# A change to a kernel

A Trainium2 kernel in raw Bass. Each change is traced through the code before it is run; then its result is given, and at the end why.

## The inputs

From the reference program:

~~~python
D_MODEL = 2048
BATCH = 1
SEQ = 512
DEPTH = 1
DEC_BATCH = 8
DEC_SEQ = 8
PAST_LEN = 4096
PAGE_SIZE = 128
A_HEAD = 64
A_WIDTH = D_MODEL // 2
A_HEADS = A_WIDTH // A_HEAD
A_DECAY_LORA = 64
A_ICL_LORA = 64
A_GATE_LORA = 160
A_GN_EPS = 64e-5
B_HEADS = 8
B_QK_HEAD = (D_MODEL // 2) // B_HEADS
B_V_HEAD = 2 * B_QK_HEAD
B_QK_WIDTH = B_HEADS * B_QK_HEAD
B_V_WIDTH = B_HEADS * B_V_HEAD
RET_CHUNK = 128
ROT_BASE = 10000.0
N_KEYS = 128
N_EXPERTS = N_KEYS * N_KEYS
PEER_HEADS = 8
PEER_QDIM = 256
PEER_TOPK = 16
PEER_BLOCK = 128
NORM_EPS = 1e-6
SHIFT_W = 3 * A_WIDTH + A_DECAY_LORA + A_ICL_LORA + A_GATE_LORA
A_SPLITS = [A_WIDTH, 2 * A_WIDTH, 3 * A_WIDTH, 3 * A_WIDTH + A_DECAY_LORA,
            3 * A_WIDTH + A_DECAY_LORA + A_ICL_LORA]
IN_SPLITS = [SHIFT_W, SHIFT_W + B_QK_WIDTH, SHIFT_W + 2 * B_QK_WIDTH,
             SHIFT_W + 2 * B_QK_WIDTH + B_V_WIDTH, SHIFT_W + 2 * B_QK_WIDTH + 2 * B_V_WIDTH]
IN_W = IN_SPLITS[-1] + 2 * D_MODEL
def setup_inputs(seed: int = 0) -> dict:
    key = jax.random.key(seed)
    ks = jax.random.split(key, 32)
    def nrm(k, shape, scale):
        return jax.random.normal(k, shape, F32) * scale
    L = DEPTH
    return {
        'x_prompt': nrm(ks[0], (BATCH, SEQ, D_MODEL), 1.0),
        'x_sample': nrm(ks[1], (DEC_BATCH, DEC_SEQ, D_MODEL), 1.0),
        'state_shift': nrm(ks[2], (L, DEC_BATCH, SHIFT_W), 1.0),
        'state_wkv': nrm(ks[3], (L, DEC_BATCH, A_HEADS, A_HEAD, A_HEAD), 0.3),
        'state_ret': nrm(ks[4], (L, DEC_BATCH, B_HEADS, B_QK_HEAD, B_V_HEAD), 0.3),
        'norm1': 1.0 + nrm(ks[5], (L, D_MODEL), 0.02),
        'w_in': nrm(ks[6], (L, D_MODEL, IN_W), D_MODEL ** -0.5),
        'mu_shift': jax.random.uniform(ks[7], (L, SHIFT_W), F32),
        'w0': jax.random.uniform(ks[8], (L, A_WIDTH), F32, -4.0, 1.0),
        'w_w2': nrm(ks[9], (L, A_DECAY_LORA, A_WIDTH), 0.1 * A_DECAY_LORA ** -0.5),
        'a0': nrm(ks[10], (L, A_WIDTH), 0.1),
        'w_a2': nrm(ks[11], (L, A_ICL_LORA, A_WIDTH), 0.1 * A_ICL_LORA ** -0.5),
        'w_g2': nrm(ks[12], (L, A_GATE_LORA, A_WIDTH), A_GATE_LORA ** -0.5),
        'k_k': 0.85 + nrm(ks[13], (L, A_WIDTH), 0.05),
        'k_a': 1.0 + nrm(ks[14], (L, A_WIDTH), 0.05),
        'r_k': nrm(ks[15], (L, A_WIDTH), 0.1),
        'lnx_w': 1.0 + nrm(ks[16], (L, A_WIDTH), 0.02),
        'lnx_b': nrm(ks[17], (L, A_WIDTH), 0.02),
        'w_pa': nrm(ks[18], (L, A_WIDTH, D_MODEL), A_WIDTH ** -0.5),
        'w_pb': nrm(ks[19], (L, B_V_WIDTH, D_MODEL), B_V_WIDTH ** -0.5),
        'w_out': nrm(ks[20], (L, D_MODEL, D_MODEL), D_MODEL ** -0.5),
        'norm2': 1.0 + nrm(ks[21], (L, D_MODEL), 0.02),
        'peer_wq': nrm(ks[22], (L, D_MODEL, PEER_HEADS * PEER_QDIM), D_MODEL ** -0.5),
        'peer_keys': nrm(ks[23], (L, PEER_HEADS, 2, N_KEYS, PEER_QDIM // 2), (PEER_QDIM // 2) ** -0.5),
        'peer_u': nrm(ks[24], (L, N_EXPERTS, D_MODEL), D_MODEL ** -0.5),
        'peer_v': nrm(ks[25], (L, N_EXPERTS, D_MODEL), PEER_HEADS ** -0.5),
        'norm_f': 1.0 + nrm(ks[26], (D_MODEL,), 0.02),
    }
def setup_inputs(seed=0):
    import zlib
    import numpy as np
    out = dict(_drawn_inputs(seed))
    spreads = {}
    factors = {'w_w2': 6.602, 'lnx_w': 10.471, 'lnx_b': 10.995, 'norm_f': 24.264, 'norm2': 9.109}
    for name, (base, spread) in spreads.items():
        noise = np.random.default_rng([zlib.crc32(name.encode()), seed]).standard_normal(out[name].shape)
        drawn = base * np.exp(spread * noise) if base else spread * noise
        out[name] = jnp.asarray(drawn.astype(out[name].dtype))
    for name, factor in factors.items():
        out[name] = (out[name] * factor).astype(out[name].dtype)
    return out
~~~

## The kernel

This version passes the check below. Parts that the changes do not touch are left out, as marked.

~~~python
from contextlib import ExitStack
import numpy as np
import concourse.bass as bass
from concourse import mybir
F32 = mybir.dt.float32
F32R = mybir.dt.float32r
U32 = mybir.dt.uint32
ALU = mybir.AluOpType
ACT = mybir.ActivationFunctionType
AX = mybir.AxisListType
P = 128
D = 2048
DC = D // P
TP = 512
NSEQ, LSEQ = 8, 8
TS = NSEQ * LSEQ
T = TP + TS
HT = T // 2
HEAD = 64
PAIRS = 8
C = 64
NCH = T // C
GRP = 3
PAST = 4096
PH = 8
NK = 128
TOPK = 16
NTT = -(-T // P)
LEAST = -3.0e38
TC = 48
LORA = 288
# ... lines 32 to 40 left out
class Steps:
    def __init__(self, sem, names):
        self.sem, self.names, self.n = sem, {x: k + 1 for k, x in enumerate(names)}, len(names)
# ... lines 44 to 50 left out
    def step(self, name):
        assert self.names[name] == self.told % self.n + 1, (name, self.told)
        self.told += 1
# ... lines 54 to 67 stand in the diff
    return ap.rearrange("p (a b) -> p a b", a=2)
def project(pe, out, weight, act, k=DC):
    for c in range(k):
        for h in range(2):
            last = pe.matmul(out[:, h, :], weight[:, c, :], act[:, c, h * HT:(h + 1) * HT],
                             start=(c == 0), stop=(c == k - 1))
    return last
def project3(pe, out, wh, wl, ah, al, k=DC):
# ... lines 76 to 86 left out
def low(dve, out, whole, high):
    return dve.tensor_tensor(out, whole, high.bitcast(F32), ALU.subtract)
def norm_stage(nc, K, tag, src, dst, gain, load=None, store=None, parts=None):
    with ExitStack() as ctx:
        ld = [ctx.enter_context(nc.semaphore(tag + f"_loaded{q}")) for q in range(4)]
        sq = ctx.enter_context(nc.semaphore(tag + "_squared"))
        ss = ctx.enter_context(nc.semaphore(tag + "_summed"))
        ms = ctx.enter_context(nc.semaphore(tag + "_mean"))
        rs = ctx.enter_context(nc.semaphore(tag + "_rstd"))
        dn = ctx.enter_context(nc.semaphore(tag + "_normed"))
        st = ctx.enter_context(nc.semaphore(tag + "_stored"))
        hi = ctx.enter_context(nc.semaphore(tag + "_high"))
# ... lines 99 to 143 left out
def inverse_plan():
    return [
# ... lines 146 to 158 left out
        ("Z", "J", "B", "Z", None, None),
    ]
def rwkv_stage(nc, K, a):
    with ExitStack() as ctx:
        def sb(name, shape):
# ... lines 164 to 172 stand in the diff
        par = sb("par", [P, PAIRS, 10])
        lmu = sb("lmu", [P, 3])
# ... lines 175 to 183 left out
        zx = sb("zx", [P, 3, 1 + TP + NSEQ * (LSEQ + 1)])
        dif = sb("dif", [P, T])
        rs, ks, vs = sb("rs", [P, T]), sb("ks", [P, T]), sb("vs", [P, T])
        lo0, lo1, lo2 = sb("lo0", [P, T]), sb("lo1", [P, T]), sb("lo2", [32, T])
        kk, ksq, cs, cse = sb("kk", [P, T]), sb("ksq", [P, T]), sb("cs", [P, T]), sb("cse", [P, T])
        sg, at, winc, gg = sb("sg", [P, T]), sb("at", [P, T]), sb("winc", [P, T]), sb("gg", [P, T])
        kf, bb, rk = sb("kf", [P, T]), sb("bb", [P, T]), sg
# ... lines 191 to 203 stand in the diff
        so = sb("so", [P, NSEQ, HEAD])
        gm, gv = sb("gm", [P, NCH]), sb("gv", [P, NCH])
        oo = sb("oo", [P, T])
# ... lines 207 to 212 stand in the diff
        plan = inverse_plan()
        by_vector = ("F2", "D2", "DT")
        products = [(n, g) for n in range(len(plan)) for g in range(len(groups))]
        def label(n, g):
            return f"{g}_{plan[n][0]}"
# ... lines 218 to 221 left out
        chain = [f"{x}{c}" for c in range(NCH - 1) for x in "RUSY"]
        pe_s = Steps(sem("tensor"), ["w", "a", "g", "ss", "bon"] + [f"x{c}" for c in range(NCH)] + inv + chain
                     + ["sR", "s8", "sY", "sU", "sV", "sS", "yT"])
        v_s = Steps(sem("vector"), ["sh_r", "sh_k", "ksq", "sh_v", "cse", "max", "rp", "b", "pq", "bv"]
# ... lines 226 to 228 left out
        a_s = Steps(sem("scalar"), ["sg", "at", "gg", "rkk", "exp"]
                    + [f"tv{c}" for c in range(NCH)] + to_act
                    + [f"Y{c}" for c in range(NCH - 1)] + ["rstd"])
        p_s = Steps(sem("pool"), ["kp"])
        made, copied, gate_out = sem("tile_made"), sem("tile_copied"), sem("gate_stored")
        rows_in, rows_out = Steps(sem("rows_in"), "rkv"), Steps(sem("rows_out"), "rkv")
        stream = Stream(PAIRS, "rkv")
# ... lines 236 to 261 stand in the diff
        padz = sem("zeroed")
        Z = [K.ps[:, 0:2, 0:HT], K.ps[:, 2:4, 0:HT]]
        X = [K.ps[:, 4 + b, :] for b in range(4)]
        W, A = K.ps[:, 4:6, 0:HT], K.ps[:, 6:8, 0:HT]
# ... lines 266 to 268 left out
        def evacuate(act, z, src, n=P):
            cur, _, scur, _ = views(z, n)
            act.copy(cur[:, 0:HT], src[0:n, 0, :])
            act.copy(cur[:, HT:TP], src[0:n, 1, 0:TP - HT])
            return act.copy(scur, src[0:n, 1, TP - HT:HT].rearrange("p (b l) -> p b l", b=NSEQ))
# ... lines 274 to 291 left out
            return pool.tensor_copy(s[:, :, 0], shin[0:n, t, :])
        CONSTS = 16 * (7 + 2 * 6)
# ... lines 294 to 300 stand in the diff
            for h, r in enumerate(ROWS2):
                own = slice(C * h, C * h + C)
                sp.dma_start(medge[r, 0, 1, :], a["c_moff"][r, own]).then_inc(consts, 16)
# ... lines 304 to 329 stand in the diff
                    low_weights(i + 1)
                for t in range(per):
                    n = stream.first[i] + t
                    if t == per - 1 and i < PAIRS - 1:
                        sp.wait_ge(v_s.sem, v_s.of(i, "sS"))
# ... lines 335 to 337 left out
                    if x == "g":
                        sp.wait_ge(copied, n + 1)
                        sp.dma_start(K.gate_raw[j], gbuf[:, :]).then_inc(gate_out, 16)
            sp.wait_ge(gate_out, 16 * stream.gates)
        @block.gpsimd
        def _(pool):
# ... lines 344 to 349 left out
            pool.drain().then_inc(padz, 1)
            pool.wait_ge(consts, CONSTS)
            for t, n in ((0, P), (1, P), (2, 32)):
                if t == 2:
                    pool.wait_ge(lsh, 1)
# ... lines 355 to 364 stand in the diff
                for t, x in enumerate("rkv"):
                    pool.wait_ge(v_s.sem, v_s.of(i, "sh_" + x, 1))
                    first_rows(pool, zx[:, t, :], 3 * i + t).then_inc(rows_in.step(x), 1)
                    pool.drain()
                for t, x in enumerate("rkv"):
                    pool.wait_ge(copied, number(x, i) + 1)
                    last_rows(pool, zx[:, t, :], 3 * i + t).then_inc(rows_out.step(x), 1)
                    pool.drain()
            pool.wait_ge(lsh, 3)
            rows(0)
            for i in range(PAIRS):
                pool.wait_ge(v_s.sem, v_s.of(i, "rp"))
                pool.wait_ge(a_s.sem, a_s.of(i, "exp"))
                pool.tensor_tensor(kf[:, :], kf[:, :], cs[:, :], ALU.mult).then_inc(p_s.step("kp"), 1)
# ... lines 379 to 403 stand in the diff
                    act.wait_ge(v_s.sem, v_s.of(j, "sh_" + x, 1))
                    act.wait_ge(rows_out.sem, rows_out.of(j, x, 1))
                    evacuate(act, zx[:, "rkv".index(x), :], Z[n % 2]).then_inc(copied, 1)
# ... lines 407 to 419 stand in the diff
                act.wait_ge(pe_s.sem, pe_s.of(i, "a"))
                act.activation(halves(at[:, :]), A, ACT.Sigmoid, bias=par[:, i, 4:5]).then_inc(a_s.step("at"), 1)
                act.wait_ge(pe_s.sem, pe_s.of(i, "g"))
                act.wait_ge(v_s.sem, v_s.of(i, "oa", 1))
                act.copy(halves(gg[:, :]), W).then_inc(a_s.step("gg"), 1)
# ... lines 425 to 431 left out
                act.activation(cs[:, :], cs[:, :], ACT.Exp, scale=DECAY).then_inc(a_s.step("exp"), 1)
# ... lines 433 to 455 left out
                act.activation(gv[:, :], gv[:, :], ACT.Exp, scale=-0.5).then_inc(a_s.step("rstd"), 1)
# ... lines 457 to 465 left out
            act.wait_ge(shst, 16)
            act.wait_ge(stored, 48 * PAIRS + 48)
# ... lines 468 to 496 stand in the diff
                for h in range(2):
                    tt = slice(h * HT, (h + 1) * HT)
                    last = pe.matmul(W[:, h, :], low2[0:64, 0:P], lo0[0:64, tt], start=True, stop=True)
                last.then_inc(pe_s.step("w"), 1)
            def both(out, lhs, rhs, start=True, stop=True):
# ... lines 502 to 508 stand in the diff
            for i in range(PAIRS):
                fill(i, "w")
                pe.wait_ge(v_s.sem, v_s.of(i, "oa", 1))
                for h in range(2):
                    tt = slice(h * HT, (h + 1) * HT)
# ... lines 514 to 516 left out
                pe.wait_ge(a_s.sem, a_s.of(i, "sg"))
# ... lines 518 to 615 left out
                pe.wait_ge(v_s.sem, v_s.of(i, "sU"))
                both(X[1][:, 0:HEAD], xm[:, c, 1, :], uu[:, :], stop=False)
                both(X[1][:, 0:HEAD], xm[:, c, 3, :], v, start=False).then_inc(pe_s.step("sV"), 1)
# ... lines 619 to 621 left out
                both(X[0], k, cse[:, 0:NSEQ * HEAD], start=False).then_inc(pe_s.step("sS"), 1)
                fill(i, "sS")
                pe.wait_ge(v_s.sem, v_s.of(i, "yn"))
                for c in range(NCH):
                    last = both(X[2 + c // 5][:, C * (c % 5):C * (c % 5) + C], yn[:, c, :], eye[:, :])
                last.then_inc(pe_s.step("yT"), 1)
                if i < PAIRS - 1:
                    decay_rows(i + 1)
# ... lines 630 to 638 stand in the diff
            dve.wait_ge(padz, 1)
            eye3 = eye[:, :].unsqueeze(1)
            for i in range(PAIRS):
                def shifted(x, slot, mu, out):
                    dve.wait_ge(copied, number(x, i) + 1)
                    dve.wait_ge(rows_in.sem, rows_in.of(i, x))
# ... lines 645 to 656 stand in the diff
                dve.tensor_tensor(cse[:, :], cs[:, :], sg[:, :], ALU.subtract).then_inc(v_s.step("cse"), 1)
                dve.drain()
                dve.wait_ge(pe_s.sem, pe_s.of(i, "ss"))
                dve.tensor_scalar(halves(rk[:, :]), A, 1e-24, None, ALU.max).then_inc(v_s.step("max"), 1)
                dve.drain()
                dve.wait_ge(a_s.sem, a_s.of(i, "at"))
# ... lines 663 to 678 left out
                dve.tensor_tensor(pq[:, :, 1, :], by_chunk(rs), by_chunk(winc), ALU.mult).then_inc(v_s.step("pq"), 1)
                dve.wait_ge(pe_s.sem, pe_s.of(i, "bon"))
                dve.tensor_tensor(halves(ksq[:, :]), W, halves(vs[:, :]), ALU.mult).then_inc(v_s.step("bv"), 1)
                dve.drain()
                for c in range(NCH):
                    kind = c // (NCH - 1)
                    x = X[c % 2][:, 0:5 * C].rearrange("p (a b) -> p a b", a=5)
                    dve.wait_ge(pe_s.sem, pe_s.of(i, f"x{c}"))
                    dve.tensor_tensor(edge[:, c, :, :], x[:, 0:2, :], medge[:, kind, :, :], ALU.mult)
# ... lines 688 to 694 stand in the diff
                    name, _, _, to, plus, minus = plan[n]
                    s = slice(GRP * g, GRP * g + GRP)
                    src = X[j % 4][:, 0:GRP * C].rearrange("p (a b) -> p a b", a=GRP)
# ... lines 698 to 707 left out
                    elif name in by_vector:
                        dve.wait_ge(pe_s.sem, pe_s.of(i, label(n, g)))
                        dve.tensor_copy(mats[to][:, s, :], src).then_inc(v_s.step(label(n, g)), 1)
                dve.drain()
                dve.wait_ge(stored, 48 * i + 48)
                for c in range(NCH - 1):
# ... lines 714 to 719 left out
                    dve.wait_ge(pe_s.sem, pe_s.of(i, f"S{c}"))
                    end = C * c + C - 1
# ... lines 722 to 727 stand in the diff
                    dve.drain()
                    return dve.tensor_reduce(out, big[:, :, :].rearrange("p b v -> p v b"), AX.X, ALU.add)
# ... lines 730 to 733 left out
                dve.scalar_tensor_tensor(out=rn[:, :], in0=X[1][:, 0:HEAD], scalar=-1.0, in1=r1,
                                         op0=ALU.mult, op1=ALU.subtract).then_inc(v_s.step("s8"), 1)
                dve.drain()
                dve.wait_ge(pe_s.sem, pe_s.of(i, "sY"))
                own_rows(X[2], y1).then_inc(v_s.step("sY"), 1)
                dve.drain()
                dve.wait_ge(pe_s.sem, pe_s.of(i, "sU"))
                dve.tensor_copy(uu[:, :], X[3][:, 0:HEAD]).then_inc(v_s.step("sU"), 1)
# ... lines 742 to 746 left out
                dve.wait_ge(pe_s.sem, pe_s.of(i, "sV"))
                dve.tensor_tensor(yy[:, NCH - 1, :], X[1][:, 0:HEAD], y1, ALU.add).then_inc(v_s.step("sV"), 1)
# ... lines 749 to 762 left out
                dve.tensor_scalar(gv[:, :], gv[:, :], 1.0 / HEAD, GN_EPS, ALU.mult, ALU.add).then_inc(v_s.step("var"), 1)
                dve.wait_ge(pe_s.sem, pe_s.of(i, "sS"))
                last_w = winc[:, TP + LSEQ - 1:T:LSEQ].unsqueeze(2).broadcast_to([P, NSEQ, HEAD])
                dve.tensor_tensor(so[:, :, :], X[0].rearrange("p (b v) -> p b v", b=NSEQ), s0[:, :, :], ALU.add)
                dve.drain()
# ... lines 768 to 774 stand in the diff
                for b, lo, hi in ((0, 0, 5 * C), (1, 5 * C, T)):
                    dve.tensor_scalar(kk[:, lo:hi], X[2 + b][:, 0:hi - lo], par[:, i, 8:9], par[:, i, 9:10],
                                      ALU.mult, ALU.add)
                dve.drain()
                dve.tensor_tensor(kk[:, :], kk[:, :], ksq[:, :], ALU.add)
                dve.drain()
                dve.tensor_tensor(oo[:, :], kk[:, :], gg[:, :], ALU.mult).then_inc(v_s.step("oa"), 1)
                dve.drain()
# ... lines 783 to 788 stand in the diff
        def sem(name):
            return ctx.enter_context(nc.semaphore("ret_" + name))
        TILES = ["q", "k", "v0", "v1", "g0", "g1"]
        FILL = 4
        NT = NRC + 1
        raw = sb("w", [P, 2, DC, P])
        wh, wl = sb("wh", [P, 2, DC, P], F32R), sb("wl", [P, 2, DC, P], F32R)
# ... lines 796 to 814 left out
        tiles = [(x, 0) for x in TILES[:4]]
# ... lines 816 to 828 left out
        starts, ends, total = {}, {}, 0
# ... lines 830 to 834 left out
        def ended(i, x):
            return [4 + len(TILES) * i + t for t in ends[x]]
        pe_s = Steps(sem("tensor"), ["swq", "swk", "t0", "t1", "t2"]
                     + [f"s{c}" for c in range(NT)] + [x for c in range(NRC) for x in (f"o{c}", f"R{c}")]
                     + [f"o{NRC}"] + [f"RS{p}" for p in range(4)] + ["ss"])
        v_s = Steps(sem("vector"), ["q", "k"] + [f"s{c}" for c in range(NT)]
# ... lines 841 to 847 stand in the diff
        Z = [K.ps[:, 2 * n:2 * n + 2, 0:HT] for n in range(2)]
        X = [K.ps[:, 4 + b, :] for b in range(4)]
        XX = [K.ps[:, 4 + 2 * b:6 + 2 * b, 0:HT] for b in range(2)]
        def chunk(c):
            return slice(RC * c, RC * c + (RC if c < NRC else TS))
        block = ctx.enter_context(nc.Block())
        @block.sync
        def _(sp):
            def load(n):
                if n < len(tiles):
                    x, j = tiles[n]
                    if x == "G":
                        src = a["w_ga"][j] if j < DC else a["w_gb"][j - DC]
                    else:
                        src = a["w_ret"][j, TILES.index(x)]
                    if n >= 2:
                        sp.wait_ge(split_l, n - 1)
                    sp.dma_start(raw[:, n % 2, :, :], src).then_inc(w_in[n % 2], 16)
# ... lines 866 to 882 left out
            for i in range(HB):
                for t in range(len(TILES)):
# ... lines 885 to 890 left out
                    if tiles[n][0] == "G":
                        sp.wait_ge(copied, n + 1)
                        sp.dma_start(K.gate_raw[tiles[n][1]], gbuf[:, :]).then_inc(gate_out, 16)
            sp.wait_ge(gate_out, 16 * FILL)
        @block.tensor
        def _(pe):
            pe_s.ahead(pe)
            def pieces(lo, hi):
                for m in range(lo, hi):
                    n, c = m // DC, m % DC
                    z, w, v = Z[n % 2], wh[:, n % 2, c, :], wl[:, n % 2, c, :]
                    if c == 0:
# ... lines 903 to 910 stand in the diff
                        pe.matmul(z[:, h, :], w, K.low[:, c, t], start=False, stop=False)
                    for h in range(2):
                        t = slice(h * HT, (h + 1) * HT)
                        last = pe.matmul(z[:, h, :], v, K.high[:, c, t], start=False, stop=(c == DC - 1))
                    if c == DC - 1:
                        last.then_inc(made, 1)
# ... lines 917 to 994 left out
        def _(act):
# ... lines 996 to 1003 left out
            def tile_out(n):
# ... lines 1005 to 1016 left out
                elif x in ("g0", "g1"):
                    act.wait_ge(v_s.sem, v_s.of(j, "ob", 1))
                    last = act.activation(halves(gate[:, int(x[1]), :]), z, ACT.Silu)
                else:
                    act.wait_ge(gate_out, 16 * (j - K.gates_made + FILL))
# ... lines 1022 to 1029 stand in the diff
                part(n + 2)
            def head(i):
                def finished(x):
# ... lines 1033 to 1067 left out
        def _(dve):
            v_s.ahead(dve)
            def part(n):
                if n < len(tiles):
# ... lines 1072 to 1080 stand in the diff
            def head(i):
                own = head_constants(i)
# ... lines 1083 to 1134 left out
                dve.wait_ge(pe_s.sem, pe_s.of(i, "ss"))
# ... lines 1136 to 1147 left out
def merge_a_stage(nc, K, a, m):
    with ExitStack() as ctx:
        def sb(name, shape, dt=F32):
            return ctx.enter_context(nc.sbuf_tensor("ma_" + name, shape, dt))
        def sem(name):
            return ctx.enter_context(nc.semaphore("ma_" + name))
# ... lines 1154 to 1159 left out
        before = {x: [sum(y == x for y, _ in units[:u]) for u in range(len(units) + 1)] for x in "gp"}
        K.gb_raw = K.gate_raw[DC:2 * DC]
        oh, oa = sb("oa_high", [P, PAIRS, T], F32R), sb("oa", [P, PAIRS, T])
        ol = overlaid(nc, "ma_oa_low", [P, PAIRS, T])
        raw, high, lows = (sb(n, [P, 2, DC, P], dt) for n, dt in (("w", F32), ("high", F32R), ("low", F32R)))
        ga, gb = sb("ga", [P, 2, T]), sb("gb", [P, 2, T])
        Z = [K.ps[:, 2 * n:2 * n + 2, 0:HT] for n in range(4)]
        w_in, ga_in = [sem("w_in0"), sem("w_in1")], [sem("ga_in0"), sem("ga_in1")]
        oa_in, oa_high, oa_split = sem("oa_in"), sem("oa_high"), sem("oa_split")
        split_h, split_l, made = sem("weights_high"), sem("weights_low"), sem("made")
        opened, merged, copied, stored = sem("gate_opened"), sem("merged"), sem("gate_copied"), sem("gate_stored")
        block = ctx.enter_context(nc.Block())
        @block.sync
        def _(sp):
            def load(u):
                x, j = units[u]
                if x == "p":
                    src = a["w_pa"][j]
                else:
                    src = a["w_ga"][j] if j < DC else a["w_gb"][j - DC]
                if u >= 2:
                    sp.wait_ge(split_l, u - 1)
                sp.dma_start(raw[:, u % 2, 0:deep[x], :], src).then_inc(w_in[u % 2], 16)
# ... lines 1183 to 1260 left out
class Pairs:
    def __init__(self, nc, ctx, tag, a_names, v_names):
        def sb(name, dt=F32):
            return ctx.enter_context(nc.sbuf_tensor(tag + name, [P, 2, DC, P], dt))
        def sem(name):
            return ctx.enter_context(nc.semaphore(tag + name))
        self.raw, self.high, self.low = sb("w"), sb("w_high", F32R), sb("w_low", F32R)
        self.pe_s = Steps(sem("tensor"), ["0", "1"])
        self.a_s, self.v_s = Steps(sem("scalar"), a_names), Steps(sem("vector"), v_names)
        self.wt, self.first = [sem("w_in0"), sem("w_in1")], sem("first_parts")
# ... lines 1271 to 1275 left out
def merge_b_stage(nc, K, a, m, m_low, oh, m_high):
    with ExitStack() as ctx:
        def sem(name):
            return ctx.enter_context(nc.semaphore("mb_" + name))
# ... lines 1280 to 1282 left out
        W = Pairs(nc, ctx, "mb_", ["s0", "h0", "r0", "s1", "h1", "r1"], ["m0", "l0", "r0", "m1", "l1", "r1"])
        pe_s, a_s, v_s = W.pe_s, W.a_s, W.v_s
        gates, loaded = [sem("gate_in0"), sem("gate_in1")], [sem(f"ob_in{q}") for q in range(4)]
        Z = [K.ps[:, 2 * u:2 * u + 2, 0:HT] for u in range(2)]
# ... lines 1287 to 1334 left out
        def _(dve):
# ... lines 1336 to 1344 left out
            def body(i, last):
                for u in range(2):
                    total = m[:, 2 * i + u, :]
# ... lines 1348 to 1361 left out
def out_stage(nc, K, a, m_high, m_low, x1):
    K.x1_sb = x1
    with ExitStack() as ctx:
        W = Pairs(nc, ctx, "out_", ["h0", "h1"], ["0", "l0", "1", "l1"])
        pe_s, a_s, v_s = W.pe_s, W.a_s, W.v_s
        loaded = ctx.enter_context(nc.semaphore("out_x_in"))
        Z = [K.ps[:, 2 * u:2 * u + 2, 0:HT] for u in range(2)]
# ... lines 1369 to 1418 left out
def route_stage(nc, K, a, top_v, top_i):
    with ExitStack() as ctx:
        def sb(name, shape, dt=F32):
            return ctx.enter_context(nc.sbuf_tensor("rt_" + name, shape, dt))
        def sem(name):
            return ctx.enter_context(nc.semaphore("rt_" + name))
        w = sb("w", [P, DC, P])
        wh, wl = sb("wh", [P, 2, DC, P], F32R), sb("wl", [P, 2, DC, P], F32R)
# ... lines 1427 to 1434 left out
        wt, loaded, zeroed, first = sem("w"), sem("keys_in"), sem("zeroed"), sem("first_parts")
        saved = sem("x1_saved")
        K.x1 = nc.dram_tensor("x1_kept", (P, DC, T), F32, kind="Internal").ap()
        K.h = nc.dram_tensor("h_kept", (ROWS, P, T), F32, kind="Internal").ap()
# ... lines 1439 to 1536 left out
    K.top = top_v, top_i
def gates_stage(nc, K, a, slots):
# ... lines 1539 to 1543 left out
    with ExitStack() as ctx:
        def sem(name):
            return ctx.enter_context(nc.semaphore("ah_" + name))
        def sb(name, shape, dt=F32):
            return ctx.enter_context(nc.sbuf_tensor("ah_" + name, shape, dt))
# ... lines 1549 to 1554 left out
        total = sb("total", [P, PH])
# ... lines 1556 to 1575 left out
        Z = [K.ps[:, 2 * n:2 * n + 2, 0:HT] for n in range(2)]
# ... lines 1577 to 1757 left out
def experts_stage(nc, K, a, x1):
    R, HD, W = 4, DC // 2, 512
    HALVES = 2 * ROWS // R
    FULL = TP // P
    with ExitStack() as ctx:
        def sb(name, shape, dt=F32):
            return ctx.enter_context(nc.sbuf_tensor("va_" + name, shape, dt))
        def sem(name):
            return ctx.enter_context(nc.semaphore("va_" + name))
# ... lines 1767 to 1780 left out
        made, added, x_in, s_in = sem("made"), sem("added"), sem("x1_in"), sem("sel_in")
        zeroed, turned, summed = sem("zeroed"), sem("turned"), sem("summed")
        OUTS_HALF = 2 * NTT
        Z = [K.ps[:, n, :] for n in range(8)]
# ... lines 1785 to 1832 left out
        def _(pe):
            pe.sem_inc(made, OUTS_HALF)
            def half(i, k, left):
# ... lines 1836 to 1840 left out
                for o, bank, m, w in outputs(k):
                    pe.wait_ge(added, OUTS_HALF * n + o + 1)
                    for j in range(R):
                        high, lows = (vh[:, k % 2, j, W * w:W * w + W], vl[:, k % 2, j, W * w:W * w + W])
# ... lines 1845 to 2021 left out
def build(nc, a):
    K = Kit()
    with ExitStack() as ctx:
        K.ps = ctx.enter_context(nc.psum_tensor("ps", [P, 8, 512], F32))
        K.ones = ctx.enter_context(nc.sbuf_tensor("ones", [P, P], F32))
        K.ident = ctx.enter_context(nc.sbuf_tensor("ident", [P, P], F32))
        K.half30 = ctx.enter_context(nc.sbuf_tensor("half30", [P, 1], F32))
        K.hn = ctx.enter_context(nc.sbuf_tensor("hn", [P, DC, T], F32))
        K.low, m_high, K.hh = (overlaid(nc, n, [P, DC, T]) for n in ("hn_low", "m_high", "hn2_high"))
        K.oa = nc.dram_tensor("oa", (PAIRS, P, T), F32, kind="Internal").ap()
        K.ob = nc.dram_tensor("ob", (HB, P, 2, T), F32, kind="Internal").ap()
# ... lines 2033 to 2045 left out
        with nc.sbuf_tensor("x1a", [P, DC, T], F32) as xt:
# ... lines 2047 to 2049 left out
        K.high, ob_high = (overlaid(nc, n, [P, DC, T]) for n in ("hn_high", "ob_high"))
        K.gb = nc.dram_tensor("gb", (DC, P, T), F32, kind="Internal").ap()
        ret_stage(nc, K, a)
        g2 = ctx.enter_context(nc.sbuf_tensor("g2", [P, 2, DC], F32))
        with nc.sbuf_tensor("m", [P, DC, T], F32) as m:
# ... lines 2055 to 2065 left out
        K.gates = nc.dram_tensor("gates", (P, T // TC, ROWS, TC), F32, kind="Internal").ap()
        with nc.sbuf_tensor("hn2_low", [P, DC, T], F32R) as K.hl:
            with nc.sbuf_tensor("hn2", [P, DC, T], F32) as hn2:
                norm_stage(nc, K, "n2", x1, hn2, g2[:, 0, :], parts=(K.hh, K.hl))
            with nc.sbuf_tensor("slots", [P, 3, NTT * P], F32) as slots:
                with (nc.sbuf_tensor("top_v", [P, NTT, 2 * PH, TOPK], F32) as top_v,
                      nc.sbuf_tensor("top_i", [P, NTT, 2 * PH, TOPK], F32) as top_i):
# ... lines 2073 to 2076 left out
        with nc.sbuf_tensor("y_sb", [P, DC, T], F32) as y:
            norm_stage(nc, K, "nf", x1, y, g2[:, 1, :], store=a["y"])
def kernel(**inputs):
# ... lines 2080 to 2084 left out
    a.update({n: nc.dram_tensor(n, s, F32, kind="ExternalOutput").ap() for n, s in OUTS.items()})
# ... lines 2086 to 2089 left out
    rkv = sh[:, :3 * PAIRS].reshape(P, PAIRS, 3, 1 + NSEQ).transpose(3, 2, 1, 0).reshape(1 + NSEQ, 3 * PAIRS * P)
# ... lines 2091 to 2097 left out
~~~

## The check

Each version is built for the chip and then run in the instruction-level simulator with its race detector on. The run must end, and the outputs must be finite and agree with the reference within bounds. A version can fail by a data race, a semaphore race, a deadlock, NaN or inf, wrong values, a read of memory that it has not written, or a refusal by the build. The simulator fills memory that was never written with NaN and refuses most reads of bytes that still belong to an earlier tile.

## Change 1, to the kernel above

~~~diff
--- before.py
+++ after.py
@@ -54,14 +54,14 @@
         return self.sem
 class Stream:
     def __init__(self, pairs, per_pair):
-        self.tiles = [(x, 0) for x in "rkv"]
+        self.tiles = [("l", n) for n in range(3)] + [(x, 0) for x in "rkv"]
         gate = 0
         for i in range(pairs):
             for x in (per_pair if i < pairs - 1 else "g" * len(per_pair)):
                 self.tiles.append((x, gate if x == "g" else i + 1))
                 gate += x == "g"
         self.gates = gate
-        self.first = [3 + len(per_pair) * i for i in range(pairs + 1)]
+        self.first = [6 + len(per_pair) * i for i in range(pairs + 1)]
     def number(self, x, i):
         return self.tiles.index((x, i))
 def halves(ap):
@@ -164,9 +164,10 @@
             return ctx.enter_context(nc.sbuf_tensor("rwkv_" + name, shape, F32))
         def sem(name):
             return ctx.enter_context(nc.semaphore("rwkv_" + name))
-        ring = sb("weights", [P, 3, DC, P])
-        lora_w = ring[:, :, :, :].rearrange("p a b c -> p (a b c)")[:, 0:DC * LORA]\
-            .rearrange("p (c n) -> p c n", c=DC)
+        K.hn_high = ctx.enter_context(nc.sbuf_tensor("rwkv_hn_high", [P, DC, T], F32R))
+        K.hn_high_at = nc.sbuf_base - 4 * DC * T
+        raw = sb("w", [P, DC, P])
+        wh, wl = (ctx.enter_context(nc.sbuf_tensor("rwkv_" + n, [P, 2, DC, P], F32R)) for n in ("wh", "wl"))
         low2 = sb("low2", [P, 2 * P])
         low3 = sb("low3", [32, P])
         s0 = sb("s0", [P, NSEQ, HEAD])
@@ -191,13 +192,10 @@
         pq = sb("pq", [P, NCH, 2, C])
         xm = sb("xm", [P, NCH, 4, C])
         edge = sb("edge", [P, NCH, 2, C])
-        ilow = sb("ilow", [P, NCH, C])
         tok = sb("tok", [P, NCH, 3, C])
-        zz = sb("zz", [P, NCH, C])
-        mats = {x: sb("m" + x, [P, NCH, C]) for x in "ABEGHJL"}
         st = sb("st", [P, 2, HEAD])
         rn, uu = sb("rn", [P, HEAD]), sb("uu", [P, HEAD])
-        yy, yn = sb("yy", [P, NCH, HEAD]), sb("yn", [P, NCH, HEAD])
+        yy = sb("yy", [P, NCH, HEAD])
         big = um = cs[:, 0:NSEQ * HEAD].rearrange("p (b v) -> p b v", b=NSEQ)
         vm = cse[:, 0:NSEQ * HEAD].rearrange("p (b v) -> p b v", b=NSEQ)
         r1, y1 = kk[:, 0:HEAD], kk[:, HEAD:2 * HEAD]
@@ -207,6 +205,8 @@
         ROWS2 = [slice(HEAD * h, HEAD * h + HEAD) for h in range(2)]
         def by_chunk(x):
             return x[:, :].rearrange("p (c t) -> p c t", c=NCH)
+        ilow, zz, yn = by_chunk(kf), by_chunk(bb), by_chunk(vs)
+        mats = {x: by_chunk(y) for x, y in zip("ABEGHJL", (rs, ks, kk, at, sg, cs, cse))}
         def part(x, c):
             return x[:, C * c:C * c + C]
         groups = [range(g * GRP, (g + 1) * GRP) for g in range(NCH // GRP)]
@@ -236,26 +236,23 @@
         tiles, number, per = stream.tiles, stream.number, 3
         K.gates_made = stream.gates
         K.gate_raw = nc.dram_tensor("gate_raw", (2 * DC, P, T), F32, kind="Internal").ap()
-        after = {"w": 5, "a": 3, "g": 3, "ss": 10, "bon": 13, "x": 2, "sY": 3, "sU": 3, "sV": 1, "sS": 15}
-        after.update({x[0]: 1 for x in plan})
-        after.update({x: 1 for x in chain if x[0] != "Y"})
+        after = {"w": 2, "a": 2, "g": 2, "ss": 5, "bon": 7, "x": 1, "f4": 1, "e2": 1, "sY": 1, "sU": 2, "sS": 8}
+        after.update({x: 1 for x in chain if x[0] in "RU"})
         points = ["w", "a", "g", "ss", "bon", "x"] + [x[0] for x in plan] + chain + ["sY", "sU", "sV", "sS"]
         ends, starts, total = {}, {}, 0
         for x in points:
             starts[x] = total
             total += after.get(x, 0)
-            ends[x] = [m // 32 for m in range(starts[x], total) if m % 32 == 31]
-        assert total == 32 * per, total
-        assert ends["sS"] == [per - 1]
+            ends[x] = [m // DC for m in range(starts[x], total) if m % DC == DC - 1]
+        assert total == DC * per, total
+        assert ends["bon"] == [0] and ends["U5"] + ends["R5"] == [1] and ends["sS"] == [2]
         consts = sem("consts")
-        lw = sem("lora_weights")
-        wt = [sem(f"tile_in{n}") for n in range(3)]
+        w_in, split_h, split_l = sem("tile_in"), sem("tile_high"), [sem("tile_low0"), sem("tile_low1")]
+        hn_h, hn_l = sem("hn_high"), sem("hn_low")
         small, state_in = sem("small_weights"), sem("state_in")
         stored = sem("stored")
         shst = sem("shift_stored")
-        lz = sem("lora_projected")
         lin = sem("lora_shift_in")
-        lev = sem("lora_evacuated")
         lsh = sem("lora_shifted")
         ldn = sem("lora_done")
         lout = sem("lora_shift_out")
@@ -294,7 +291,21 @@
         block = ctx.enter_context(nc.Block())
         @block.sync
         def _(sp):
-            sp.dma_start(lora_w, a["w_lora"]).then_inc(lw, 16)
+            def load(n):
+                if n < len(tiles):
+                    x, j = tiles[n]
+                    if n:
+                        sp.wait_ge(split_l[(n - 1) % 2], (n - 1) // 2 + 1)
+                    if x == "l":
+                        m = min(LORA - P * j, P)
+                        sp.dma_start(raw[:, :, 0:m], a["w_lora"][:, :, P * j:P * j + m]).then_inc(w_in, 16)
+                    else:
+                        if x == "g":
+                            src = a["w_ga"][j] if j < DC else a["w_gb"][j - DC]
+                        else:
+                            src = a["w_rkv"][j, "rkv".index(x)]
+                        sp.dma_start(raw[:, :, :], src).then_inc(w_in, 16)
+            load(0)
             for dst, src in ((par, "w_par"), (lmu, "lora_mu"), (shin, "shift_in"), (one0, "c_one0"),
                              (mseq, "c_mseq"), (blk, "c_blk"), (eye, "c_sel")):
                 sp.dma_start(dst[:], a[src]).then_inc(consts, 16)
@@ -304,26 +315,15 @@
                 sp.dma_start(medge[r, :, 0, :], a["c_mlow"][r, :, own]).then_inc(consts, 16)
                 for n, src in enumerate((0, 2, 1, 3)):
                     sp.dma_start(mask[r, :, n, :], a["c_mask"][r, :, src, own]).then_inc(consts, 16)
-            def load(n):
-                if n < len(tiles):
-                    x, j = tiles[n]
-                    if n >= 3:
-                        sp.wait_ge(made, n - 2)
-                    if x == "g":
-                        src = a["w_ga"][j] if j < DC else a["w_gb"][j - DC]
-                    else:
-                        src = a["w_rkv"][j, "rkv".index(x)]
-                    sp.dma_start(ring[:, n % 3, :, :], src).then_inc(wt[n % 3], 16)
             def low_weights(i):
                 sp.dma_start(low2[:, :], a["w_low2"][i]).then_inc(small, 16)
                 sp.dma_start(low3[:, :], a["w_low3"][i]).then_inc(small, 16)
-            sp.wait_ge(lz, 3)
-            for n in range(3):
+            for n in range(1, 4):
                 load(n)
             low_weights(0)
             sp.dma_start(s0[:, :, :], a["wkv_in"][0]).then_inc(state_in, 16)
-            for n in range(3):
-                load(n + 3)
+            for n in range(4, 9):
+                load(n)
             for i in range(PAIRS):
                 if i < PAIRS - 1:
                     sp.wait_ge(pe_s.sem, pe_s.of(i, "g"))
@@ -355,10 +355,10 @@
                 first_rows(pool, zx[:, t % 2, :], PAIRS * 3 + t, n).then_inc(lin, 1)
                 pool.drain()
                 if t == 1:
-                    pool.wait_ge(lev, 1)
+                    pool.wait_ge(copied, 1)
                     last_rows(pool, zx[:, 0, :], PAIRS * 3, P).then_inc(lout, 1)
             for t, n in ((1, P), (2, 32)):
-                pool.wait_ge(lev, t + 1)
+                pool.wait_ge(copied, t + 1)
                 last_rows(pool, zx[:, t % 2, :], PAIRS * 3 + t, n).then_inc(lout, 1)
                 pool.drain()
             def rows(i):
@@ -379,25 +379,33 @@
                 pool.drain()
                 if i < PAIRS - 1:
                     rows(i + 1)
+                    n = stream.first[i] + 4
+                    pool.wait_ge(split_h, n + 1)
+                    pool.tensor_tensor(wl[:, n % 2, :, :], raw[:, :, :], wh[:, n % 2, :, :].bitcast(F32), ALU.subtract)\
+                        .then_inc(split_l[n % 2], 1)
         @block.scalar
         def _(act):
             a_s.ahead(act)
             act.sem_inc(stored, 48)
-            for t, n in ((0, P), (1, P), (2, 32)):
-                act.wait_ge(lz, t + 1)
-                act.wait_ge(padz, 1)
-                if t == 2:
-                    act.wait_ge(lsh, 1)
-                    act.wait_ge(lout, 1)
-                evacuate(act, zx[:, t % 2, :], Z[t % 2], n).then_inc(lev, 1)
-            act.wait_ge(lsh, 3)
-            act.activation(lo0[0:64, :], lo0[0:64, :], ACT.Tanh)
-            act.activation(lo1[:, :], lo1[:, :], ACT.Sigmoid)
-            act.activation(lo2[:, :], lo2[:, :], ACT.Sigmoid).then_inc(ldn, 1)
+            def high(n):
+                if n < len(tiles):
+                    x, j = tiles[n]
+                    m = min(LORA - P * j, P) if x == "l" else P
+                    if n >= 2:
+                        act.wait_ge(made, n - 1)
+                    act.wait_ge(w_in, 16 * n + 16)
+                    act.copy(wh[:, n % 2, :, 0:m], raw[:, :, 0:m]).then_inc(split_h, 1)
             def copy_out(n):
                 x, j = tiles[n]
                 act.wait_ge(made, n + 1)
-                if x == "g":
+                if x == "l":
+                    act.wait_ge(padz, 1)
+                    if j == 2:
+                        act.wait_ge(lsh, 1)
+                        act.wait_ge(lout, 1)
+                    m = min(LORA - P * j, P)
+                    evacuate(act, zx[:, j % 2, :], Z[n % 2], m).then_inc(copied, 1)
+                elif x == "g":
                     act.wait_ge(gate_out, 16 * j)
                     act.copy(halves(gbuf[:, :]), Z[n % 2]).then_inc(copied, 1)
                 else:
@@ -407,13 +415,26 @@
             def finished(i, names):
                 for x in names:
                     for t in ends[x]:
+                        high(stream.first[i] + t + 2)
                         copy_out(stream.first[i] + t)
             def decay_gate(i):
                 act.wait_ge(pe_s.sem, pe_s.of(i, "w"))
                 act.wait_ge(v_s.sem, v_s.of(i, "b", 1))
                 act.activation(halves(sg[:, :]), W, ACT.Sigmoid, bias=par[:, i, 3:4]).then_inc(a_s.step("sg"), 1)
+            high(0)
+            for c in range(DC):
+                act.copy(K.hn_high[:, c, :], K.hn[:, c, :]).then_inc(hn_h, 1)
+            high(1)
+            for n in range(3):
+                high(n + 2)
+                copy_out(n)
+            act.wait_ge(lsh, 3)
+            act.activation(lo0[0:64, :], lo0[0:64, :], ACT.Tanh)
+            act.activation(lo1[:, :], lo1[:, :], ACT.Sigmoid)
+            act.activation(lo2[:, :], lo2[:, :], ACT.Sigmoid).then_inc(ldn, 1)
             act.wait_ge(lout, 3)
-            for n in range(3):
+            for n in range(3, 6):
+                high(n + 2)
                 copy_out(n)
             decay_gate(0)
             for i in range(PAIRS):
@@ -468,29 +489,29 @@
         @block.tensor
         def _(pe):
             pe_s.ahead(pe)
-            pe.wait_ge(lw, 16)
-            for t, n in ((0, P), (1, P), (2, 32)):
-                if t == 2:
-                    pe.wait_ge(lev, 1)
-                for c in range(DC):
-                    for h in range(2):
-                        last = pe.matmul(Z[t % 2][0:n, h, :], lora_w[:, c, P * t:P * t + n],
-                                         K.hn[:, c, h * HT:(h + 1) * HT], start=(c == 0), stop=(c == DC - 1))
-                last.then_inc(lz, 1)
-            pe.wait_ge(lev, 3)
             def project_pieces(lo, hi):
-                for m in range(lo, hi):
-                    n, c, h = m // 32, m % 32 // 2, m % 2
-                    if m % 32 == 0:
-                        pe.wait_ge(wt[n % 3], 16 * (n // 3) + 16)
+                for q in range(lo, hi):
+                    n, c = q // DC, q % DC
+                    x, j = tiles[n]
+                    m = min(LORA - P * j, P) if x == "l" else P
+                    z, w, v = Z[n % 2][0:m], wh[:, n % 2, c, 0:m], wl[:, n % 2, c, 0:m]
+                    if c == 0:
+                        pe.wait_ge(split_l[n % 2], n // 2 + 1)
                         if n >= 2:
                             pe.wait_ge(copied, n - 1)
-                    last = pe.matmul(Z[n % 2][:, h, :], ring[:, n % 3, c, :], K.hn[:, c, h * HT:(h + 1) * HT],
-                                     start=(c == 0), stop=(c == DC - 1))
-                    if m % 32 == 31:
+                    if n == 0:
+                        pe.wait_ge(hn_l, c + 1)
+                    for h in range(2):
+                        t = slice(h * HT, (h + 1) * HT)
+                        pe.matmul(z[:, h, :], w, K.hn_high[:, c, t], start=(c == 0), stop=False)
+                        pe.matmul(z[:, h, :], w, K.low[:, c, t], start=False, stop=False)
+                    for h in range(2):
+                        t = slice(h * HT, (h + 1) * HT)
+                        last = pe.matmul(z[:, h, :], v, K.hn_high[:, c, t], start=False, stop=(c == DC - 1))
+                    if c == DC - 1:
                         last.then_inc(made, 1)
             def fill(i, x):
-                m = 32 * stream.first[i] + starts[x]
+                m = DC * stream.first[i] + starts[x]
                 project_pieces(m, m + after.get(x, 0))
             def decay_rows(i):
                 pe.wait_ge(small, 32 * i + 32)
@@ -502,7 +523,7 @@
                 for r in ROWS2:
                     last = pe.matmul(out[r], lhs[r], rhs[r], start=start, stop=stop)
                 return last
-            project_pieces(0, 96)
+            project_pieces(0, 6 * DC)
             pe.wait_ge(ldn, 1)
             pe.wait_ge(consts, CONSTS)
             decay_rows(0)
@@ -630,9 +651,25 @@
         @block.vector
         def _(dve):
             v_s.ahead(dve)
+            def lows(n, quarters=range(4)):
+                if n < len(tiles):
+                    x, j = tiles[n]
+                    m = min(LORA - P * j, P) if x == "l" else P
+                    if 0 in quarters:
+                        dve.wait_ge(split_h, n + 1)
+                    k = slice(4 * quarters[0], 4 * quarters[-1] + 4)
+                    last = low(dve, wl[:, n % 2, k, 0:m], raw[:, k, 0:m], wh[:, n % 2, k, 0:m])
+                    if 3 in quarters:
+                        last.then_inc(split_l[n % 2], 1)
+            lows(0)
+            for c in range(DC):
+                dve.wait_ge(hn_h, c + 1)
+                low(dve, K.low[:, c, :], K.hn[:, c, :], K.hn_high[:, c, :]).then_inc(hn_l, 1)
+            lows(1)
             dve.wait_ge(consts, CONSTS)
             for t, (n, out) in enumerate(((P, lo0), (P, lo1), (32, lo2))):
-                dve.wait_ge(lev, t + 1)
+                lows(t + 2)
+                dve.wait_ge(copied, t + 1)
                 dve.wait_ge(lin, t + 1)
                 shift(dve, zx[:, t % 2, :], lmu[0:n, t:t + 1], out, n).then_inc(lsh, 1)
                 dve.drain()
@@ -645,12 +682,18 @@
                     shift(dve, zx[:, slot, :], par[:, i, mu:mu + 1], out).then_inc(v_s.step("sh_" + x), 1)
                     dve.drain()
                 shifted("r", 0, 0, rs)
+                if i == 0:
+                    lows(5)
                 shifted("k", 1, 1, ks)
                 dve.tensor_scalar(kk[:, :], ks[:, :], par[:, i, 5:6], None, ALU.mult)
                 dve.drain()
                 dve.tensor_tensor(ksq[:, :], kk[:, :], kk[:, :], ALU.mult).then_inc(v_s.step("ksq"), 1)
                 dve.drain()
+                if i == 0:
+                    lows(6)
                 shifted("v", 2, 2, vs)
+                if i == 0:
+                    lows(7)
                 dve.wait_ge(a_s.sem, a_s.of(i, "sg"))
                 dve.tensor_tensor_scan(cs[:, :], one0[:, :], sg[:, :], 0.0, ALU.mult, ALU.add)
                 dve.drain()
@@ -688,7 +731,7 @@
                     dve.tensor_tensor(xm[:, c, :, :], x[:, 1:5, :], mask[:, kind, :, :], ALU.mult)\
                         .then_inc(v_s.step(f"mx{c}"), 1)
                 dve.drain()
-                dve.scalar_tensor_tensor(out=ilow[:, :, :], in0=edge[:, :, 0, :], scalar=-1.0,
+                dve.scalar_tensor_tensor(out=ilow, in0=edge[:, :, 0, :], scalar=-1.0,
                                          in1=eye3.broadcast_to([P, NCH, C]), op0=ALU.mult, op1=ALU.add)\
                     .then_inc(v_s.step("il"), 1)
                 for j, (n, g) in enumerate(products):
@@ -722,6 +765,10 @@
                     dve.tensor_scalar(st[:, (c + 1) % 2, :], X[3][:, 0:HEAD], winc[:, end:end + 1], None, ALU.mult)\
                         .then_inc(v_s.step(f"S{c}"), 1)
                     dve.drain()
+                    if c < 4:
+                        lows(stream.first[i] + 2, (c,))
+                    elif c >= 6:
+                        lows(stream.first[i] + 3, range(2 * c - 12, 2 * c - 10))
                 seq = mseq[:, :].unsqueeze(2).broadcast_to([P, NSEQ, HEAD])
                 def own_rows(bank, out):
                     dve.tensor_tensor(big[:, :, :], bank.rearrange("p (b v) -> p b v", b=NSEQ), seq, ALU.mult)
@@ -768,7 +815,7 @@
                 dve.tensor_tensor(so[:, :, :], so[:, :, :], last_w, ALU.mult).then_inc(v_s.step("sS"), 1)
                 dve.drain()
                 dve.wait_ge(a_s.sem, a_s.of(i, "rstd"))
-                dve.tensor_tensor(yn[:, :, :], yy[:, :, :], gv[:, :].unsqueeze(2).broadcast_to([P, NCH, HEAD]), ALU.mult)\
+                dve.tensor_tensor(yn, yy[:, :, :], gv[:, :].unsqueeze(2).broadcast_to([P, NCH, HEAD]), ALU.mult)\
                     .then_inc(v_s.step("yn"), 1)
                 dve.drain()
                 dve.wait_ge(pe_s.sem, pe_s.of(i, "yT"))
@@ -783,6 +830,8 @@
 def ret_stage(nc, K, a):
     K.x1_at = nc.sbuf_base - 4 * DC * T
     K.hn_at = K.low.manual_sbuf_range[0]
+    assert K.hn_high_at == K.x1_at
+    K.high = K.hn_high
     with ExitStack() as ctx:
         def sb(name, shape, dt=F32):
             return ctx.enter_context(nc.sbuf_tensor("ret_" + name, shape, dt))
@@ -841,7 +890,6 @@
                     + [f"R{c}" for c in range(NRC)] + [f"RS{p}" for p in range(4)] + ["ms", "ob"])
         a_s = Steps(sem("scalar"), ["vt0", "vt1", "vt2"] + [f"o{c}" for c in range(NT)] + ["sq", "rstd"])
         w_in = [sem("w_in0"), sem("w_in1")]
-        hn_h, hn_l = sem("hn_high"), sem("hn_low")
         made, split_h, split_l, copied = sem("tile_made"), sem("weights_high"), sem("weights_low"), sem("tile_copied")
         cons, consts, r0s, stored = [sem("head_consts0"), sem("head_consts1")], sem("consts"), sem("state_in"), sem("stored")
         gate_out = sem("gate_stored")
@@ -903,8 +951,6 @@
                         pe.wait_ge(split_l, n + 1)
                         if n >= 2:
                             pe.wait_ge(copied, n - 1)
-                    if n == 0:
-                        pe.wait_ge(hn_l, c + 1)
                     for h in range(2):
                         t = slice(h * HT, (h + 1) * HT)
                         pe.matmul(z[:, h, :], w, K.high[:, c, t], start=(c == 0), stop=False)
@@ -1022,8 +1068,6 @@
                     last = act.copy(halves(gbuf[:, :]), z)
                 last.then_inc(copied, 1)
             part(0)
-            for c in range(DC):
-                act.copy(K.high[:, c, :], K.hn[:, c, :]).then_inc(hn_h, 1)
             part(1)
             for n in range(4):
                 tile_out(n)
@@ -1072,9 +1116,6 @@
                     dve.wait_ge(split_h, n + 1)
                     low(dve, wl[:, n % 2, :, :], raw[:, n % 2, :, :], wh[:, n % 2, :, :]).then_inc(split_l, 1)
             part(0)
-            for c in range(DC):
-                dve.wait_ge(hn_h, c + 1)
-                low(dve, K.low[:, c, :], K.hn[:, c, :], K.high[:, c, :]).then_inc(hn_l, 1)
             for n in range(1, 6):
                 part(n)
             dve.wait_ge(consts, 48)
~~~

### Trace

1. The hunks, in order.
- `Stream`: three `("l", n)` tiles come first, and `first[i]` = 6+3i.
- `ring` and `lora_w` give way to `K.hn_high` (F32R), one `raw` slot, and `wh`, `wl` (F32R, two slots each).
- `ilow`, `zz`, `yn` and `mats` become views of `kf`, `bb`, `vs` and `rs, ks, kk, at, sg, cs, cse`.
- `after` is recounted in 16 pieces per tile, with new asserts.
- New semaphores: `w_in`, `split_h`, `split_l[0/1]`, `hn_h`, `hn_l`. `lw`, `wt`, `lz` and `lev` go.
- SP: new `load`, with loads 0 to 8 before the loop.
- Pool: `lev` becomes `copied`, and Pool writes `wl` for tile `first[i]+4`.
- ACT: `high(n)`, the `hn_high` copies, and the LoRA evacuation inside `copy_out`.
- PE: three-term `project_pieces`.
- DVE: `lows(n)` and the `K.low` split.
- `ret_stage`: asserts the address, sets `K.high = K.hn_high`, and drops its own split of `hn`.

2. Asserts. Do the counts hold?
- w2, a2, g2, ss5 and bon7 cover pieces 0 to 17. Piece 15 lies in bon (11 to 17), so `ends["bon"] == [0]`.
- x takes piece 18, and f4 and e2 take 19 and 20, provided the plan carries those names. The plan lines are left out.
- R0=21, U0=22, and so on to R5=31, so `ends["R5"] == [1]`.
- U7=36, sY=37, sU=38 to 39, sS=40 to 47. The total is 48 = `DC * per`, and `ends["sS"] == [2]`.
The asserts agree with the arithmetic.

3. Space. One `[P, T]` fp32 tile is 2304 bytes per partition.
- Added: `hn_high` 36864, `raw` 8192, `wh` and `wl` 32768, a total of 77824.
- Removed: `ring` 24576 and ten chunk tiles 23040, a total of 47616.
- Net growth is 30208 bytes.
Lines 175 to 183 and some of the allocations in `build` are left out, so the total cannot be formed. The same holds for `assert K.hn_high_at == K.x1_at`: both sides come from `nc.sbuf_base` at points whose live allocations are not all printed.

4. Prologue. Does the ring of waits close? There are 30 tiles: 6 + 7·3 + 3.
- SP `load(n)` waits `split_l[(n-1)%2] >= (n-1)//2+1`, which is the low of tile n-1, the last reader of `raw`. `lows` itself waited on `split_h >= n`. The single `raw` slot and the shared `w_in` therefore carry one DMA at a time.
- ACT order: high0, hn copies, high1, then high(n+2) and copy_out(n) for n = 0 to 2.
- high(2) waits `made >= 1` and load 2, which needs lows(1). lows(1) sits early on DVE.
- DVE t=0: lows(2), then `copied >= 1`. ACT issues high2 before copy_out(0), so both waits are met.
- DVE t=1: lows(3) needs high3, which needs `made >= 2` and load 3.
- DVE t=2: lows(4), then `copied >= 3`. copy_out(2) needs `lsh >= 1` (shift t=0) and `lout >= 1` (Pool after `copied >= 1`).
No cycle appears among these.

5. Tiles 3 to 7.
- high5 needs `made >= 4` and lows(4). copy_out(3) follows.
- DVE shifted r, then lows(5). This frees load 6, high6 (`made >= 5`) and copy_out(4).
- shifted k, lows(6), high7 (`made >= 6`; tile 5 needs lows(5)), copy_out(5), shifted v, lows(7).
- SP `load(8)` waits lows(7), and `low_weights(0)` was issued after load 3, ahead of `decay_rows(0)`.
The chain resolves in order.

6. Steady trips, i=0 (`first` = 6).
- PE runs tile 6 from fill "w". At bon it finishes tile 6 and starts tile 7, waiting `split_l[1] >= 4` (lows 7) and `copied >= 6`.
- ACT after bon: high8, copy_out(6). DVE splits tile 8 in quarters at chain c=0 to 3.
- PE starts tile 8 at U5 and needs lows(8), done at c=3, and `copied >= 7`.
- Load 9 waits `split_l[0] >= 5`. ACT after R5: high9 (`made >= 8`), copy_out(7). DVE does lows(9) at c=6 with quarters 0 and 1, and at c=7 with quarters 2 and 3.
- After sS: high10 (`made >= 9`). Pool then writes `wl` slot 0 after `split_h >= 11`, so tile 8's matmuls have finished with that slot.
- For i=7 (`first` = 27): lows(29) runs. lows(30), high30 and high31 are skipped by `n < len(tiles)`. The Pool's last tile is 28, at i=6.
The SP loop line that calls `load` is left out, so its offset is not checked. The count of pre-loop loads rises from 6 to 9 with `first`, which is consistent with `first[i]+t+3`.

7. Semaphore order on `split_l[p]`. DVE and Pool both increment these semaphores. Can a wait be met by the wrong increment? Tile n+2's low needs high(n+2), which needs load n+2, lows(n+1), load n+1 and lows(n). Each increment is therefore ordered behind the previous one on the same semaphore. That chain rules out a swap.

8. Partial tile. For l2, m = 288-256 = 32. The DMA, `high`, `lows` and the matmul all use columns `0:m`, and `z = Z[0][0:32]`, so no unwritten column is read. The six matmuls per chunk keep each h in its own bank, with `start` only at c=0.

9. Aliases. Are the old contents dead?
- `ilow` and the mats are written after every `mx{c}`, which follows `x{c}`. The last reads of `kf` and `bb` on PE are in lines left out.
- `yn` overwrites `vs` after "bv" and after "sS".
- shifted v of pair i+1 follows DVE's wait on "yT".
- `sg` of i+1 waits PE "w", which follows yT.
- `at` of i+1 waits PE "a", which waits "oa".
- `cs` and `cse` are reused as `big` and `vm` after the chain's `S7` wait.
The printed lines show no unordered pair. A chain read of `kf` or `bb` after the alias is written would be in unseen lines.

10. `ret_stage` reads. `K.high` now names `rwkv_hn_high`, which ACT wrote under that same name in `rwkv_stage`. `K.low` was written by DVE there as well. The `hn_l` wait is removed, and ordering rests on the block boundary between the stages. The tensor's allocation ended with the rwkv `ExitStack`. The assert states that its bytes are those of `x1` (`x1_at`), below the `ret_` allocations, so nothing in `ret_stage` overwrites them. Where `rwkv_stage` is called relative to `x1a` is left out.

11. Operand legality. The Pool `tensor_tensor` has SBUF operands only and writes float32r. The Trainium skill does not say whether GpSimd may write that dtype. All matmul operands are F32R, written by ACT, DVE or Pool rather than by a plain DMA.

12. Weighing. No printed line gives a certain fault: the asserts, waits and slots close. The open risks, in the order they would be met, are a build refusal (30 KB more SBUF, the address assert, the Pool F32R write), then an alias race, then a read of the released `hn_high`. The riskiest new access is the Pool write of `wl[:, n % 2]`, closed by `pool.wait_ge(split_h, n + 1)` behind `act.wait_ge(made, n - 1)`. The forecast is a pass, with a build refusal as the main alternative.

Verdict before the run: it passes the check (chance of passing: 57 in 100).

### Result

The version passed the check. It also gave the right result on a Trainium2 chip.

## Why change 1 passed

A near version read memory that it had not written, or went out of bounds:

~~~text
RuntimeError: Attempt to read data for sbuf tensor hn_high_12292 (id: 65) accessed memory that's potentially conflicting with
  - rwkv_hn_high (line 167, 
~~~

From that version to this one:

~~~diff
--- before.py
+++ after.py
@@ -832,4 +832,5 @@
     K.hn_at = K.low.manual_sbuf_range[0]
     assert K.hn_high_at == K.x1_at
+    K.high = K.hn_high
     with ExitStack() as ctx:
         def sb(name, shape, dt=F32):
~~~

The riskiest place was the high half of `hn`, whose split moved from `ret_stage` into `rwkv_stage`. ACT now writes it once, `act.copy(K.hn_high[:, c, :], K.hn[:, c, :])`, into the tensor `rwkv_hn_high`. The ACT block removed from `ret_stage` held the only printed write to `K.high`, yet `pe.matmul(z[:, h, :], w, K.high[:, c, t], start=(c == 0), stop=False)` still reads it.

`build` binds `K.high` to a separate tensor: `K.high, ob_high = (overlaid(nc, n, [P, DC, T]) for n in ("hn_high", "ob_high"))`. Before the change, `ret_stage` wrote that tensor itself before reading it. The line `K.high = K.hn_high` replaces the binding, so the matmuls read the bytes under the name that wrote them.

The near version lacks only that line. Its message names the pair: a read of `hn_high_12292` conflicting with `rwkv_hn_high`. The rule is the simulator's, shown by the message: it refuses most reads of bytes that still belong to an earlier tensor. The conflict shows that the two tensors overlap; `overlaid` is left out, so whether they coincide fully is not printed. No chip run of the near version is shown. If the addresses coincide, it would likely read the right values there. This version's chip run gave the right result.

The trace in hindsight. Step 10 decided it: `K.high` names `rwkv_hn_high`, written by ACT under that name. The trace did not note that `build` otherwise binds an unwritten `overlaid` tensor, and step 12 named the Pool write of `wl` as the riskiest access, placing the `hn_high` read behind a build refusal.

One sentence is false as written. Step 11 says that all matmul operands are F32R and that none comes from a plain DMA, but the matmul that ends in `pe_s.step("w")` reads `low2`, an F32 tile that `sp.dma_start(low2[:, :], a["w_low2"][i])` loads. The sentence holds for the new projection matmuls.

Left-out lines carried steps 2 (plan names), 3 (space, address assert), 6 (`load` offset), 9 (alias reads) and 10 (call site). The pass settles the space, all asserts, the read of the released tensor and the alias order for the checker. The chip run shows the Pool float32r write gave right results on these inputs.

To carry over. When a producer moves to an earlier stage and the later stage's writes are removed, check that the name the later stage reads is the very tensor that was written. A read through a second tensor laid over the same bytes, while they still belong to the first, is in most cases refused by the simulator, and an address assert does not prevent that.
